# A change to a kernel

A Trainium2 kernel in raw Bass. Each change is traced through the code before it is run; then its result is given, and at the end why.

## The inputs

From the reference program:

~~~python
D_MODEL = 1024
BATCH = 1
SEQ = 256
DEPTH = 1
N_META = 16
S5_GROUP = 16
S5_GROUPS = 32
S5_WIDTH = S5_GROUP * S5_GROUPS
S5_STATE = 64
DT_MIN = 0.001
DT_MAX = 0.1
HG_HEADS = 4
HG_HEAD_DIM = 128
HG_WIDTH = HG_HEADS * HG_HEAD_DIM
CHUNK = 64
N_BRANCH = 2
IN_WIDTH = S5_WIDTH + 4 * HG_WIDTH + N_BRANCH * D_MODEL
IN_SPLITS = (S5_WIDTH, S5_WIDTH + HG_WIDTH, S5_WIDTH + 2 * HG_WIDTH,
             S5_WIDTH + 3 * HG_WIDTH, S5_WIDTH + 4 * HG_WIDTH)
N_EXPERTS = 32
TOP_K = 4
D_EXPERT = D_MODEL
SWIGLU_ALPHA = 1.702
SWIGLU_LIMIT = 7.0
MOE_BLOCK = 256
EPS = 1e-6
kernel_name = "hybrid_s5_hgrn2_moe_meta"
~~~

The reference program's inputs, by name, type and shape:

~~~text
x: float32 [1, 256, 1024]
meta_tokens: float32 [16, 1024]
norm1_gain: float32 [1, 1024]
w_in: float32 [1, 1024, 4608]
s5_lambda_re: float32 [1, 32, 64]
s5_lambda_im: float32 [1, 32, 64]
s5_log_dt: float32 [1, 32]
s5_b_re: float32 [1, 32, 64, 16]
s5_b_im: float32 [1, 32, 64, 16]
s5_c_re: float32 [1, 32, 16, 64]
s5_c_im: float32 [1, 32, 16, 64]
s5_d: float32 [1, 32, 16]
s5_w_glu: float32 [1, 512, 512]
hgrn_lb_logits: float32 [2, 512]
hgrn_norm_gain: float32 [1, 512]
w_branch_s5: float32 [1, 512, 1024]
w_branch_hgrn: float32 [1, 512, 1024]
w_out: float32 [1, 1024, 1024]
norm2_gain: float32 [1, 1024]
w_router: float32 [1, 1024, 32]
b_router: float32 [1, 32]
w_gate_up: float32 [1, 32, 1024, 2048]
b_gate_up: float32 [1, 32, 2048]
w_down: float32 [1, 32, 1024, 1024]
b_down: float32 [1, 32, 1024]
final_norm_gain: float32 [1024]
~~~

## The kernel

This version passes the check below. Parts that the changes do not touch are left out, as marked.

~~~python
from contextlib import ExitStack
import numpy as np
import concourse.bass as bass
from concourse import mybir
F32 = mybir.dt.float32
I32 = mybir.dt.int32
U32 = mybir.dt.uint32
ALU = mybir.AluOpType
ACT = mybir.ActivationFunctionType
AX = mybir.AxisListType.X
P = 128
META, SEQ = 16, 256
TOK = META + SEQ
D = 1024
KD = D // P
W5 = 512
KW = W5 // P
HEADS = 4
STATES = 32 * 64
ST = STATES // P
TT = SEQ // P
E = 32
TOPK = 4
SLOTS = 64
EXTRA = 20
ITEMS = E + EXTRA
UP, DOWN = 4, 2
PIECES = UP + DOWN
PC = 4096
# ... lines 30 to 39 left out
C_ID, C_TRI, C_MASK = 0, P, 2 * P
# ... lines 41 to 43 left out
C_GC = C_IS + SLOTS
C_GB = C_GC + 4
C_PI = C_GB + 2
C_SEL = C_PI + 1
C_ALL = C_SEL + META
def shape_constants():
# ... lines 50 to 66 left out
    c[:, C_SEL:C_SEL + META] = p[:, None] % 32 == np.arange(META)
    return c
def build(nc, a, out):
    with ExitStack() as ctx:
# ... lines 71 to 74 left out
        ringf = sb("ring", [P, RING * PC])
        cst = sb("cst", [P, C_ALL])
        x = sb("x", [P, TT, D])
        mixed = sb("mixed", [P, 14336])
        ones = sb("ones", [P, P])
        prow = sb("prow", [24, P])
        grow1 = sb("grow1", [8, P])
        grow = sb("grow", [2, 4 * P])
# ... lines 83 to 89 stand in the diff
        idx = sb("idx", [1, ITEMS + 4], I32)
        def at(t, lo, *dims):
            n = int(np.prod(dims))
            v = t[:, lo:lo + n]
            if len(dims) == 1:
                return v
            names = "abcd"[:len(dims)]
            return v.rearrange("p (%s) -> p %s" % (" ".join(names), " ".join(names)),
                               **{k: d for k, d in zip(names, dims)})
        gatesf, w_mix = mixed[:, 0:2 * KD * SEQ], mixed[:, 2 * KD * SEQ:14336]
        gates = gatesf.rearrange("p (a b) -> p a b", a=2 * KD)
# ... lines 101 to 106 left out
        ident = cst[:, C_ID:C_ID + P]
# ... lines 108 to 113 left out
        uT = at(ringf, L0 + 2176, KW, TOK)
# ... lines 115 to 118 left out
        blk = at(ringf, L1 + 2048, 4, 4, P)
# ... lines 120 to 123 left out
        xmn = ringf[0:META, 2 * PC:2 * PC + D]
        xm = ringf[0:META, 2 * PC + 1024:2 * PC + 1024 + D]
# ... lines 126 to 128 left out
        NT = TOK
# ... lines 130 to 133 left out
        H0 = B0 + 17 * NT
        xre = [at(ringf, H0 + i * SEQ, SEQ) for i in range(8)]
        xim = [at(ringf, H0 + (8 + i) * SEQ, SEQ) for i in range(8)]
        bre = at(ringf, H0, ST, 16)
        bim = at(ringf, H0 + 256, ST, 16)
        bb = [at(ringf, H0 + 512 + 256 * i, ST, 16) for i in range(4)]
# ... lines 140 to 154 stand in the diff
        st1 = at(ringf, M0 + 3584, KW, P)
        kh = at(ringf, M0 + 4096, KW, 144)
        qk = at(ringf, M0 + 5696, 1024)
        stot = at(ringf, M0 + 6720, 8, P)
        khT = at(ringf, M0 + 7744, KW, P)
        sg = at(ringf, M0 + 8720, KW, SEQ)
        osg = at(ringf, M0 + 9744, KW, SEQ)
        eb = at(ringf, M0 + 9744, 1024)
        kc = at(ringf, M0 + 10768, 1024)
        dec = [at(ringf, M0 + 4672, 1024), at(ringf, 2 * PC + 3072, 1024)]
        tmpl = at(rout, 512, 8, 64)
        khTm = rout[0:META, 0:W5]
        o2 = at(w_mix, 0, 1024)
        yh = at(w_mix, 0, KW, SEQ)
        orn = at(w_mix, 1024, 1024)
# ... lines 170 to 181 left out
        bgu = at(mixed, 4096, 512)
# ... lines 183 to 191 left out
        ohb = cst[:, C_MASK + 640:C_MASK + 640 + SLOTS]
        fgain = ringf[:, HOME[2] * PC:HOME[2] * PC + D]
        gain1, gain2, gain_x = pcol[:, 0:8], pcol[:, 8:16], pcol[:, 32:40]
        ps = [ctx.enter_context(nc.psum_tensor(f"ps{i}", [P, 512], F32)) for i in range(8)]
# ... lines 196 to 207 left out
        half = rout[0:1, 636:638]
        slT = rout[0:E, 640:640 + SEQ]
        wtT = rout[0:E, 896:896 + SEQ]
        islot = at(rout, 1152, TT, ITEMS + 2)
        iwt = at(rout, 1264, TT, ITEMS + 2)
        slot, wt = ([table[:, t, 0:E] for t in range(TT)] for table in (islot, iwt))
# ... lines 214 to 220 stand in the diff
                    gelu_in gelu_sig g5_ready glu_mm glu_sig q_sig og_sig logf
                    kq_ready kc_ready og_gated c_ready decay_in decay_out level_in level_mm level_used diag_mm
                    eb_out kh_in kh_exp kh_ready kh_turned khT_ready st_mm st1_ready stot_ready
# ... lines 224 to 230 stand in the diff
                    acol dch ach w_gate w_up ohb_ready h_turned hT_ready w_pickw var_in root_out""".split():
            s[n] = sem(n)
# ... lines 233 to 240 left out
        NG = len(GROUPS)
        V_GROUP = 3
# ... lines 243 to 249 stand in the diff
                q.dma_start(home(place).rearrange("p (a n) -> p a n", a=1), gu_d[:, bass.ds(e * (UP // 2) + i // 2, 1), i % 2, :])\
                    .then_inc(landed[place], 16)
# ... lines 252 to 254 left out
        def load_pair(q, e, r):
            i, place = r % PIECES, r % PLACES
            src = gu2_d[:, bass.ds(e * (UP // 2) + i // 2, 1), :] if i < UP else dn2_d[:, bass.ds(e, 1), :]
            q.dma_start(home(place, 2).rearrange("p (a n) -> p a n", a=1), src).then_inc(landed[place], 16)
# ... lines 259 to 273 left out
        def _(sp):
            for t in range(TT):
                sp.dma_start(x[:, t, :], x_d[:, t, :]).then_inc(s["xload%d" % t], 16)
            for n in range(NG):
# ... lines 278 to 281 left out
                if n == 0:
                    sp.dma_start(bre, a["s5_b_re"].rearrange("l (i g) p h -> (g p) (l i) h", g=2)).then_inc(s["bload"], 16)
                    sp.dma_start(bim, a["s5_b_im"].rearrange("l (i g) p h -> (g p) (l i) h", g=2)).then_inc(s["bload"], 16)
# ... lines 285 to 294 left out
            sp.wait_ge(s["o_mm"], 1)
            for r in (0, 1, 2):
# ... lines 297 to 303 stand in the diff
            sp.wait_ge(s["br_mm"], 16)
            sp.dma_start(wrt, a["w_router"].rearrange("l (k p) n -> p (l k) n", p=P)).then_inc(s["router_w"], 16)
            sp.dma_start(brt, a["b_router"].to_broadcast([P, E])).then_inc(s["router_b"], 16)
            for g in range(4):
                b, h = g // 2, g % 2
                sp.dma_start(bgu[E * g:E * (g + 1), :].rearrange("p (c x) -> p c x", x=8),
                             a["b_gate_up"].rearrange("l e (c h x) -> (l e) c h x", h=2, x=8)[:, 64 * b:64 * b + 64, h, :])\
                    .then_inc(s["expert_rows"], 16)
            load_piece(sp, 0, 5)
            sp.wait_ge(s["ysl_ready"], 1)
            for h in range(2):
                sp.dma_start(ysl[SLOTS * h:SLOTS * h + E, :],
# ... lines 316 to 341 left out
            sp.dma_start(fgain, a["final_norm_gain"].rearrange("(o n) -> o n", o=1).to_broadcast([P, D])).then_inc(s["lastgain"], 16)
# ... lines 343 to 347 left out
        def _(pool):
            nc.gpsimd.memset(ones[:, :], 1.0).then_inc(s["ones_set"], 1)
            pr = lambda n, k: a[n].rearrange("l (k p) -> (l k) p", p=P)
            pool.dma_start(xm[:, :], a["meta_tokens"]).then_inc(s["meta"], 16)
            pool.dma_start(prow[0:8, :], pr("norm2_gain", 8)).then_inc(s["rows"], 16)
            pool.dma_start(prow[8:16, :], pr("hgrn_lb_logits", 8)).then_inc(s["rows"], 16)
# ... lines 354 to 359 stand in the diff
            def link(ins):
                n_ach[0] += 1
                ins.then_inc(s["ach"], 1)
                act.wait_ge(s["ach"], n_ach[0])
            def f(o, i, fn, **k):
                return nc.scalar.activation(o, i, fn, **k)
            act.dma_start(small[0:ST, 0:2], a["s5_log_dt"].rearrange("l (i g) -> (l i) g", g=2)).then_inc(s["s5rows"], 16)
            act.dma_start(cst[:, 0:P], a["shape_consts"][:, 0:P]).then_inc(s["ident_in"], 16)
# ... lines 368 to 370 left out
            act.dma_start(cst[:, P:C_ALL], a["shape_consts"][:, P:C_ALL]).then_inc(s["consts"], 16)
            def root(n, v):
                act.wait_ge(s["var_in"], n)
                f(v, v, ACT.Sqrt).then_inc(s["root_out"], 1)
# ... lines 375 to 378 left out
            mean_root(small[:, 4:5], P).then_inc(s["root_out"], 1)
            act.wait_ge(s["xload1"], 16)
            link(f(xsq[1], x[:, 1, :], ACT.Square, accum_out=small[:, 5:6]))
            mean_root(small[:, 5:6], P).then_inc(s["root_out"], 1)
            act.wait_ge(s["meta"], 16)
            link(f(xmn, xm[:, :], ACT.Square, accum_out=small[0:META, 8:9]))
            mean_root(small[0:META, 8:9], META).then_inc(s["root_out"], 1)
# ... lines 386 to 389 left out
            f(s5c[:, 0, :], s5w[:, 3, :], ACT.Exp).then_inc(s["s5r_exp"], 1)
            act.wait_ge(s["s5r_ang"], 1)
            f(s5w[:, 6, :], s5c[:, 1, :], ACT.Sin, scale=TWO_PI).then_inc(s["s5r_sin"], 1)
            f(s5w[:, 7, :], s5c[:, 1, :], ACT.Sin, scale=TWO_PI / 2).then_inc(s["s5r_sin"], 1)
            def turns_of(i):
# ... lines 395 to 397 left out
                f(rnd[i % 2], turns[i % 2], ACT.Identity, bias=zero_c[:, 3:4]).then_inc(s["ph"], 1)
            def sines_of(i):
# ... lines 400 to 406 left out
                f(cosT[i % 2], absf, ACT.Sin, scale=-TWO_PI, bias=zero_c[:, 1:2]).then_inc(s["sines"], 1)
            n_proj = [0]
            def proj_copy(dst, rows=P):
# ... lines 410 to 412 left out
                f(dst, ps[n % 2][0:rows, 0:dst.free_size()], ACT.Copy).then_inc(s["proj_free"], 1)
            dsts = [uT[:, m, :] for m in range(4)]
            dsts += [kT[:, m, :] for m in range(4)] + [qT[:, m, :] for m in range(4)]
            dsts += [v_a[:, 0, :], v_a[:, 1, :], v_parts] + [ogT[:, 0, :], (v_m[:, :], META)]
            dsts += [ogT[:, m, :] for m in range(1, 4)]
            dsts += [gates[:, m, :] for m in range(16)]
            def next_proj(n=1):
                for _ in range(n):
                    d = dsts.pop(0)
                    proj_copy(*d) if isinstance(d, tuple) else proj_copy(d)
            next_proj()
            act.wait_ge(s["s5cols_ready"], 1)
# ... lines 425 to 432 stand in the diff
                    last = f(cz[:, c, :, g * 64:(g + 1) * 64], cn[:, c], ACT.Identity,
                             scale=cst[:, C_GC + 2 * c + g:C_GC + 2 * c + g + 1])
            last.then_inc(s["c_ready"], 1)
            next_proj()
            for i in range(ST):
                before, after = LOOP_TILES[i // 2]
                if i % 2 == 0:
                    next_proj(LOOP_TILES[i // 2 - 1][1] if i >= 2 else 0)
                else:
                    next_proj()
# ... lines 443 to 453 left out
                if i == ST - 2:
                    act.wait_ge(s["acol"], 1)
# ... lines 456 to 467 left out
            f(kT[:, :, 0:META], kT[:, :, 0:META], ACT.Identity, scale=-1.0, bias=ones[:, 0:1]).then_inc(s["kc_ready"], 1)
# ... lines 469 to 477 left out
            f(yt, yt, ACT.Sigmoid, scale=GELU_C).then_inc(s["gelu_sig"], 1)
# ... lines 479 to 489 left out
            for n in range(4, len(LEVELS)):
                decay_exp(n)
                next_proj()
            while dsts:
                next_proj()
            act.wait_ge(s["proj_free"], len(PROJ))
            for b in range(4):
                f(gates[:, 4 * b:4 * b + 4, :], gates[:, 4 * b:4 * b + 4, :], ACT.Sigmoid).then_inc(s["gate_sig"], 1)
# ... lines 498 to 505 stand in the diff
                    .then_inc(s["sumT_ready"], 1)
            def normed(t):
                act.wait_ge(s["inv_ready"], t + 1)
                f(x2[:, t, :], x[:, t, :], ACT.Identity, scale=small[:, 34 + t:35 + t]).then_inc(s["x2_ready"], 1)
            lay_sum(1, 0, 0, 4, 4)
            root(2, small[:, 32:33])
# ... lines 512 to 516 left out
            root(3, small[:, 33:34])
            normed(1)
            act.wait_ge(s["logits_in"], TT)
            for t in range(TT):
                f(ex[t], lg[t], ACT.Exp, bias=nmx[t]).then_inc(s["exped"], 1)
# ... lines 522 to 526 left out
            act.wait_ge(s["count_ready"], 1)
            n_items = act.value_load(idx[0:1, ITEMS:ITEMS + 1], min_val=E, max_val=ITEMS)
            def combine_parts(w):
                act.wait_ge(s["ct_mm"], w + 1)
                f(ctr, ps[3][:, 0:SEQ], ACT.Copy).then_inc(s["ct_ready"], 1)
            combine_parts(0)
            last_item = act.value_load(idx[0:1, ITEMS + 1:ITEMS + 2], min_val=E - 1, max_val=ITEMS - 1)
            with act.Fori(0, last_item) as w:
                act.wait_ge(s["gate_in"], w + 1)
                f(sgm, gt, ACT.Sigmoid, scale=1.702).then_inc(s["gate_sg"], 1)
# ... lines 537 to 541 left out
            f(sgm, gt, ACT.Sigmoid, scale=1.702).then_inc(s["gate_sg"], 1)
# ... lines 543 to 547 left out
            for t in range(TT):
                act.wait_ge(s["last_sum"], t + 1)
                link(f(squares, x[:, t, :], ACT.Square, accum_out=small[:, 40 + t:41 + t]))
                f(small[:, 40 + t:41 + t], small[:, 40 + t:41 + t], ACT.Sqrt, scale=1.0 / D, bias=zero_c[:, 2:3])\
                    .then_inc(s["root_out"], 1)
        @block.tensor
        def _(pe):
            def mm(o, l, r, start, stop):
                return nc.tensor.matmul(o, l, r, start=start, stop=stop, skip_group_check=True)
            def tr(o, i, n=P):
                return nc.tensor.transpose(o, i, ident[0:n, 0:n])
            def keep_warm(n, bank=2):
                for _ in range(n):
                    mm(ps[bank][:, 0:P], ones[:, :], ones[:, :], True, True)
            pe.wait_ge(s["ones_set"], 1)
            keep_warm(14, 7)
# ... lines 564 to 578 stand in the diff
            for j in range(3):
                last = tr(ps[4][:, j * ST:(j + 1) * ST], s5r[:, j, :], ST)
            last.then_inc(s["s5rows_turned"], 1)
            n_proj = [0]
            def proj_tile(n, m):
                q = n_proj[0]
                n_proj[0] += 1
                if (n, m) == SUM_PARTS:
                    pe.wait_ge(s["proj_free"], PROJ.index((V_GROUP, 2)) + 1)
                    mm(ps[q % 2][0:META, :], cst[:, C_SEL:C_SEL + META], v_parts, True, True).then_inc(s["proj"], 1)
# ... lines 589 to 592 left out
                if q >= 2:
                    pe.wait_ge(s["proj_free"], q - 1)
                for k in range(KD):
                    if g == V_GROUP and m == 2:
                        last = mm(ps[q % 2][32 * (k % 4):32 * (k % 4 + 1), :], xnT[:, k, 0:32], win[n % 2][:, k, :],
                                  k < 4, k >= 4)
                    elif g == V_GROUP:
                        lo, hi = ((META, META + P), (META + P, TOK))[m]
                        last = mm(ps[q % 2][0:hi - lo, :], xnT[:, k, lo:hi], win[n % 2][:, k, :], k == 0, k == KD - 1)
                    else:
                        lo = 0 if g in (0, 2) else META
                        last = mm(ps[q % 2][:, 0:TOK - lo], win[n % 2][:, k, m * P:(m + 1) * P], xnT[:, k, lo:TOK],
# ... lines 605 to 618 stand in the diff
                if t == 0:
                    pe.wait_ge(s["c_laid"], 1)
                for c in range(2):
                    for j in range(4):
                        r = 32 * j
                        o = ps[6 + t // 2][r:r + 32, (t % 2) * SEQ:(t % 2 + 1) * SEQ]
                        last = mm(o, blk[:, 2 + c, t, r:r + 32], (xre, xim)[c][(4 * t + j) % 8], c == 0, c == 1)
                last.then_inc(s["ysum"], 1)
            tiles = list(PROJ)
            def project(n=1):
                for _ in range(n):
                    proj_tile(*tiles.pop(0))
            pe.wait_ge(s["xnT_ready"], 1)
            project()
            pe.wait_ge(s["rows"], 64)
            pe.wait_ge(s["grow_in"], 16)
            pe.wait_ge(s["gain1_ready"], 1)
            tr(ps[6][:, 8:32], prow[:, :], 24)
            for j in range(4):
# ... lines 638 to 644 stand in the diff
                    last = tr(ps[2 + c][:, t * P:(t + 1) * P], bz[:, c, t, :])
            last.then_inc(s["b_turned"], 1)
            project()
# ... lines 648 to 651 left out
            for c in range(2):
                for t in range(4):
                    last = tr(ps[6 + c][:, t * P:(t + 1) * P], cz[:, c, t, :])
            last.then_inc(s["c_turned"], 1)
            for p in range(ST // 2):
                project(LOOP_TILES[p][0])
# ... lines 658 to 693 left out
            project()
# ... lines 695 to 701 left out
            project()
            level(3)
            project()
            level(4)
            project()
            level(5)
            pe.wait_ge(s["glu_sig"], 1)
# ... lines 709 to 714 stand in the diff
            project(2)
            pe.wait_ge(s["qe_ready"], 1)
            pe.wait_ge(s["st1_ready"], 1)
            pe.wait_ge(s["stot_ready"], 1)
            for h in range(HEADS):
                for c in range(TT):
                    j = 2 * h + c
                    o = ps[4 + j // 4][:, (j % 4) * P:(j % 4 + 1) * P]
# ... lines 723 to 756 stand in the diff
                        pe.wait_ge(s["mrg_ready"], k // 2 + 1)
                    last = mm(ps[bank][:, 0:hi - lo], mrg[:, k, t * P:(t + 1) * P], w_out[:, k, lo:hi], k == 0, k == KD - 1)
                last.then_inc(s["wo_mm"], 1)
            def turn_sum(n, t, lo, hi, bank):
                pe.wait_ge(s["mixed"], n)
                for k in range(lo, hi):
                    last = tr(ps[bank][:, (k - lo) * P:(k - lo + 1) * P], x[:, t, k * P:(k + 1) * P])
                last.then_inc(s["sum_turned"], 1)
            def logits(t, lo, hi, ready):
                pe.wait_ge(s["sumT_ready"], ready)
                for k in range(lo, hi):
                    last = mm(ps[(1, 5)[t]][:, 0:E], sumT[:, k, t * P:(t + 1) * P], wrt[:, k, :], k == 0, k == KD - 1)
# ... lines 769 to 781 left out
            pe.wait_ge(s["wrt_ready"], 1)
# ... lines 783 to 788 left out
            mm(ps[1][:, 64:64 + E], tri, mask[0], True, True).then_inc(s["rank_mm"], 1)
            turn_sum(5, 1, 6, 8, 4)
            logits(1, 4, 6, 4)
            keep_warm(1)
            logits(1, 6, 8, 5).then_inc(s["logit_mm"], 1)
            pe.wait_ge(s["first_picks"], 1)
            pe.wait_ge(s["x2_ready"], 1)
            gather_part(0)
            keep_warm(4)
            pe.wait_ge(s["mask_ready"], 2)
            mm(ps[5][:, 64:64 + E], tri, mask[1], True, False)
            mm(ps[5][:, 64:64 + E], ones[:, :], mask[0], False, True).then_inc(s["rank_mm"], 1)
            for t in range(TT):
                last = mm(ps[3][0:E, 0:1], mask[t], ones[:, 0:1], t == 0, t == TT - 1)
            last.then_inc(s["rank_mm"], 1)
            keep_warm(4)
# ... lines 805 to 811 stand in the diff
                    tr(ps[7][0:E, t * P:(t + 1) * P], slot[t])
                    last = tr(ps[7][0:E, (2 + t) * P:(3 + t) * P], wt[t])
                last.then_inc(s["tr_mm"], 1)
                pe.wait_ge(s["cnt_ready"], 1)
                mm(ps[3][0:E, 1:2], tri[0:E, 0:E], cx, True, True)
                mm(ps[3][0:1, 2:3], ones[0:E, 0:1], cx, True, True).then_inc(s["start_mm"], 1)
            def further_items():
                pe.wait_ge(s["oh_ready"], 1)
                further = oh[:, E:ITEMS]
                for t in range(TT):
                    o = ps[6][:, P * t:P * (t + 1)]
                    mm(o[:, 0:EXTRA], slT[:, t * P:(t + 1) * P], further, True, False)
                    mm(o[:, 0:EXTRA], neg, ohc, False, True)
                    mm(o[:, 64:64 + EXTRA], wtT[:, t * P:(t + 1) * P], further, True, True)
                mm(ps[7][0:1, 0:EXTRA], cst[0:E, C_PI:C_PI + 1], further, True, True).then_inc(s["item_mm"], 1)
# ... lines 827 to 833 left out
            def turn_gathered(w, bank):
                pe.wait_ge(s["xgs_ready"], w + 1)
                for j in range(4):
                    last = tr(ps[bank][:, j * P:(j + 1) * P], xgS.rearrange("p (c j) -> p j c", j=4)[:, j, :])
                last.then_inc(s["xg_turned"], 1)
            def turn_last(w1):
                pe.wait_ge(s["w_pickw"], w1)
                for t in range(TT):
                    last = tr(ps[3][:, t * P:(t + 1) * P], pickw[:, t, :, :].rearrange("p a b -> p (a b)"))
                last.then_inc(s["ct_mm"], 1)
            def add_last(w):
# ... lines 845 to 847 left out
                for t, sm in ((0, "comb0"), (1, "comb1")):
                    for b in range(2):
# ... lines 850 to 857 stand in the diff
                on = (lambda v: v) if q is None else pe.snap
                def place(i):
                    r = m * PIECES + i
                    count = landing(r, q, last_round)
                    if count is not None:
# ... lines 863 to 874 stand in the diff
                        for b in range(2):
                            for h in range(2):
                                last = mm(ps[b][SLOTS * h:SLOTS * (h + 1), :], xgT[:, i % 2, j, i // 2, :], piece[:, j, b, h, :, :],
# ... lines 878 to 907 left out
            pe.wait_ge(s["count_ready"], 1)
# ... lines 909 to 917 left out
        def _(dve):
            n_dch = [0]
            V = nc.vector
            def link(ins):
                n_dch[0] += 1
                ins.then_inc(s["dch"], 1)
                dve.wait_ge(s["dch"], n_dch[0])
            def tt(o, i0, i1, op):
                return V.tensor_tensor(out=o, in0=i0, in1=i1, op=op)
            def ts(o, i, s1, s2, op0, op1=None):
                return V.tensor_scalar(o, i, s1, s2, op0, op1) if op1 is not None else V.tensor_scalar(o, i, s1, None, op0)
            def stt(o, i0, sc, i1, op0, op1):
                return V.scalar_tensor_tensor(out=o, in0=i0, scalar=sc, in1=i1, op0=op0, op1=op1)
            def wide(col, n):
                return col.unsqueeze(2).to_broadcast([col.shape[0], col.shape[1], n])
            MU, AD, SU = ALU.mult, ALU.add, ALU.subtract
            V.memset(zero_c[:, 0:1], 0.0)
# ... lines 935 to 959 stand in the diff
            tt(xnT[:, :, 0:META], ps[5][:, 0:KD * META].rearrange("p (a n) -> p a n", a=KD), wide(gain1, META), MU)\
                .then_inc(s["xnT_ready"], 1)
            C = lambda j: s5w[:, j, :]
            lam_re, lam_im, dt_c, real, angle, whole, sine, half_sine, den_c = (C(j) for j in range(9))
            size, turn, co_re, co_im = (s5c[:, j, :] for j in range(4))
# ... lines 965 to 968 left out
            link(ts(whole, angle, float(1 / (2 * np.pi)), MAGIC, MU, AD))
            link(ts(whole, whole, MAGIC, None, SU))
# ... lines 971 to 976 left out
            ts(turn, turn, -0.5, None, ALU.max).then_inc(s["s5r_ang"], 1)
# ... lines 978 to 986 left out
            link(stt(half_sine, half_sine, -2.0, size, MU, AD))
            link(ts(half_sine, half_sine, -1.0, None, AD))
# ... lines 989 to 992 left out
            tt(co_re, co_re, real, AD)
            link(tt(co_im, co_im, angle, SU))
            tt(co_re, co_re, den_c, MU)
            tt(co_im, co_im, den_c, MU).then_inc(s["s5cols_ready"], 1)
# ... lines 997 to 1018 stand in the diff
                return n_dch[0]
            def after(n):
                dve.wait_ge(s["dch"], n)
            def fraction(i):
                dve.wait_ge(s["ph"], i + 1)
# ... lines 1024 to 1030 stand in the diff
            last.then_inc(s["b_laid"], 1)
            fraction(1)
            z = slice(META, TOK)
            for i in range(ST):
                re, im = ps[2 + 2 * (i % 2)][:, 0:TOK], ps[3 + 2 * (i % 2)][:, 0:TOK]
# ... lines 1036 to 1066 left out
                tt(xim[i % 8], rot[1][:, z], rot[3][:, z], AD).then_inc(s["xs5"], 1)
# ... lines 1068 to 1074 left out
            dve.wait_ge(s["ones_set"], 1)
# ... lines 1076 to 1085 left out
            def level_decay(n):
# ... lines 1087 to 1091 left out
                tt(d[:, :, m:2 * m], b[:, :, m:2 * m], mid, SU).then_inc(s["decay_in"], 1)
# ... lines 1093 to 1130 left out
            tt(kh[:, :, META:META + P], kh[:, :, META:META + P], kc3[:, :, 0:P], MU).then_inc(s["kh_ready"], 1)
# ... lines 1132 to 1166 left out
            for h in range(HEADS):
                last = stt(st1[:, h, :], st0[:, h, :], eb[:, h * SEQ + P - 1:h * SEQ + P], ps[7][:, h * P:(h + 1) * P], MU, AD)
            last.then_inc(s["st1_ready"], 1)
            for b in range(2):
                dve.wait_ge(s["o2_ready"], b + 1)
                last = tt(orn[:, 512 * b:512 * b + 512], ps[4 + b][:, :],
                          ogT[:, 2 * b:2 * b + 2, :].rearrange("p a b -> p (a b)"), MU)
            last.then_inc(s["og_used"], 1)
            def merge(br, b):
                dve.wait_ge(s["gate_sig"], 2 * br + 2)
                dve.wait_ge(s["br_mm"], 8 * br + 2 * b + 2)
# ... lines 1178 to 1193 stand in the diff
                link(merge(1, b))
                tt(mrg[:, 2 * b:2 * b + 2, :], mrg[:, 2 * b:2 * b + 2, :], gates[:, KD + 2 * b:KD + 2 * b + 2, :], AD)\
# ... lines 1196 to 1198 left out
            V.memset(neg, -float(SLOTS))
# ... lines 1200 to 1202 left out
            V.tensor_copy(oh[:, 0:E], ident[0:E, 0:E])
            for g in range(1, 4):
                V.tensor_copy(oh_up[g - 1][:, 0:E], ident[E * g:E * (g + 1), E * g:E * (g + 1)])
# ... lines 1206 to 1210 left out
            expert_of(0).then_inc(s["ohb_ready"], 1)
            def add_mixers(n, t, lo, hi, bank):
                dve.wait_ge(s["wo_mm"], n)
                tt(x[:, t, lo:hi], ps[bank][:, 0:hi - lo], x[:, t, lo:hi], AD).then_inc(s["mixed"], 1)
            def second_norm(t):
                link(V.tensor_tensor_reduce(x2[:, t, :], x[:, t, :], x[:, t, :], 1.0, 0.0, MU, AD, small[:, 32 + t:33 + t]))
                ts(small[:, 32 + t:33 + t], small[:, 32 + t:33 + t], 1.0 / D, EPS, MU, AD).then_inc(s["var_in"], 1)
            def inverse(t):
                dve.wait_ge(s["root_out"], 4 + t)
                V.reciprocal(small[:, 34 + t:35 + t], small[:, 32 + t:33 + t]).then_inc(s["inv_ready"], 1)
            def chosen(t):
                dve.wait_ge(s["inv_ready"], t + 1)
# ... lines 1223 to 1229 left out
                V.tensor_reduce(mask[t], hit.rearrange("p k e -> p e k"), AX, AD).then_inc(s["mask_ready"], 1)
                ts(nmx[t], mx[t][:, 0:1], -1.0, None, MU).then_inc(s["logits_in"], 1)
# ... lines 1232 to 1240 left out
            tt(wrt, wrt, wide(gain2, E), MU).then_inc(s["wrt_ready"], 1)
# ... lines 1242 to 1244 left out
            dve.wait_ge(s["mixed"], 2)
# ... lines 1246 to 1251 left out
            dve.wait_ge(s["mixed"], 5)
# ... lines 1253 to 1256 left out
            pick_part(0, 0).then_inc(s["first_picks"], 1)
# ... lines 1258 to 1279 left out
            def take_gathered(w, bank):
                dve.wait_ge(s["xg_turned"], w + 1)
                tt(xgT.rearrange("p b j h n -> p (b j h) n"), ps[bank][:, :].rearrange("p (a n) -> p a n", a=KD),
                   wide(gain_x, SLOTS), MU).then_inc(s["xg_ready"], 1)
# ... lines 1284 to 1302 left out
            ts(idx[0:1, ITEMS:ITEMS + 1], half[:, 0:1], float(ROUND), float(E), MU, AD).then_inc(s["count_ready"], 1)
# ... lines 1304 to 1314 left out
            V.tensor_copy(wtT, ps[7][0:E, SEQ:2 * SEQ]).then_inc(s["oh_ready"], 1)
# ... lines 1316 to 1330 left out
            def one_item(w, more=True):
# ... lines 1332 to 1342 left out
                stt(up, up, 1.0, gt, AD, MU).then_inc(s["w_up"], 1)
# ... lines 1344 to 1357 left out
                if more:
                    dve.wait_ge(s["ohb_used"], w + 1)
                    expert_of(w + 1).then_inc(s["ohb_ready"], 1)
# ... lines 1361 to 1371 left out
            for t in range(TT):
                dve.wait_ge(s["root_out"], 6 + t)
                link(V.reciprocal(small[:, 42 + t:43 + t], small[:, 40 + t:41 + t]))
                stt(x2[:, t, :], x[:, t, :], small[:, 42 + t:43 + t], fgain, MU, MU).then_inc(s["w_last"], 1)
# ... lines 1376 to 1393 left out
~~~

## The check

Each version is built for the chip and then run in the instruction-level simulator with its race detector on. The run must end, and the outputs must be finite and agree with the reference within bounds. A version can fail by a data race, a semaphore race, a deadlock, NaN or inf, wrong values, a read of memory that it has not written, or a refusal by the build. The simulator fills memory that was never written with NaN and refuses most reads of bytes that still belong to an earlier tile.

## Change 1, to the kernel above

~~~diff
--- before.py
+++ after.py
@@ -83,7 +83,6 @@
         pcol = sb("pcol", [P, 40])
         s5c = sb("s5c", [P, 4, ST])
         small = sb("small", [P, 64])
-        rms = small[:, 48:64]
         zero_c = sb("zero_c", [P, 4])
         rout = sb("rout", [P, 1400])
         ix = sb("ix", [P, TT, 8], U32)
@@ -140,15 +139,15 @@
         bz = at(ringf, H0 + 1536, 2, 4, P)
         cn = at(ringf, H0 + 2560, 2, 4, 64)
         cz = at(ringf, H0 + 3072, 2, 4, P)
+        uR = at(ringf, H0 + 6144, KW, TOK)
         xsq = [at(ringf, H0 + 4096, D), at(ringf, H0 + 1536, D)]
-        dgx = [at(ringf, H0 + 5120 + P * i, P) for i in range(TT)]
-        dgm = ringf[0:META, H0 + 5376:H0 + 5376 + META]
+        xs = [at(ringf, H0 + 4096, D), at(ringf, H0 + 5120, D)]
         v_parts = xsq[0][:, 0:W5]
         M0 = B0
         y5 = at(ringf, M0, KW, SEQ)
         yt = at(ringf, M0 + 1024, KW, SEQ)
         qe = at(ringf, M0 + 1024, 1024)
-        dgs = at(ringf, M0 + 1024, 1024)
+        oms = at(ringf, M0 + 1024, 1024)
         g5 = at(ringf, M0 + 2048, KW, SEQ)
         bc = at(ringf, M0 + 3072, 1024)
         st0 = at(ringf, M0 + 3072, KW, P)
@@ -214,7 +213,7 @@
         s = {}
         for n in """consts xload0 xload1 meta rows ident_in gain1_in gain1_turned gain1_ready s5rows bload cload glu_w branch5_w branchh_w out_w expert_rows
                     router_w router_b lastgain win0 win1 out_stored
-                    ones_set xs_ready turned_x xnT_ready turned_m
+                    ones_set u_moved xs_ready turned_x xnT_ready turned_m
                     rows_turned s5rows_turned s5cols_ready s5r_exp s5r_ang s5r_sin s5r_v
                     bz_ready b_turned b_laid c_turned c_laid
                     proj proj_free bu bu_free ph rounded sines xs5 ysum
@@ -224,7 +223,7 @@
                     qe_ready o_mm o2_ready ms_mm yh_ready y5_ready gate_sig br_mm mrg_ready wo_mm
                     x2_ready logit_mm logits_in exped mask_ready
                     rank_mm slot_ready tr_mm cnt_ready start_mm oh_ready item_mm idx_ready
-                    rms_out pcol_in inv_m xm_ready ohb_used mixed sum_turned sumT_ready wrt_ready inv_ready count_ready og_used first_slots first_picks diag_ready inv_mm
+                    rms_out pcol_in inv_m xm_ready ohb_used mixed sum_turned sumT_ready wrt_ready inv_ready count_ready og_used first_picks
                     pick_ready gathered xg_ready gate_in gate_sg h_done
                     ct_mm ct_ready ysl_ready comb0 comb1 added1 piece_used w_last xgs_ready xg_turned
                     grow_in down_bias last_sum
@@ -243,7 +242,7 @@
         SUM_PARTS = (NG, 0)
         PROJ = [(n, m) for n in range(NG) for m in range(3 if GROUPS[n] == V_GROUP else 4)]
         PROJ.insert(PROJ.index((V_GROUP + 1, 1)), SUM_PARTS)
-        LOOP_TILES = [(2, 1), (2, 1), (2, 1), (1, 2), (2, 1), (2, 1), (2, 1), (2, 0)]
+        LOOP_TILES = [(3, 1), (2, 1), (2, 1), (1, 2), (2, 1), (2, 1), (2, 1), (2, 0)]
         def load_piece(q, e, r):
             i, place = r % PIECES, r % PLACES
             if i < UP:
@@ -297,7 +296,7 @@
                 load_piece(sp, 0, r)
             sp.wait_ge(s["og_used"], 1)
             load_piece(sp, 1, 7)
-            sp.wait_ge(s["inv_mm"], 1)
+            sp.wait_ge(s["yh_ready"], 2)
             sp.wait_ge(s["br_mm"], 8)
             for r in (3, 4):
                 load_piece(sp, 0, r)
@@ -354,6 +353,12 @@
             pool.dma_start(prow[16:20, :], pr("hgrn_norm_gain", 4)).then_inc(s["rows"], 16)
             pool.dma_start(grow[:, :], a["norm2_gain"].rearrange("l (i c) -> (l i) c", c=4 * P)).then_inc(s["grow_in"], 16)
             pool.dma_start(prow[20:24, :], a["s5_d"].rearrange("l (k g) h -> (l k) (g h)", k=4)).then_inc(s["rows"], 16)
+            for m in range(KW):
+                pool.wait_ge(s["proj_free"], m + 1)
+                if m:
+                    pool.wait_ge(s["u_moved"], 32 * m)
+                for h in range(2):
+                    pool.dma_start(uR[64 * h:64 * (h + 1), m, :], uT[64 * (1 - h):64 * (2 - h), m, :]).then_inc(s["u_moved"], 16)
         @block.scalar
         def _(act):
             n_ach = [0]
@@ -425,8 +430,8 @@
             act.wait_ge(s["consts"], 16)
             turns_of(0)
             turns_of(1)
-            next_proj(2)
             sines_of(0)
+            next_proj()
             act.wait_ge(s["cload"], 32)
             for c in range(2):
                 for g in range(2):
@@ -498,8 +503,10 @@
             act.wait_ge(s["o_mm"], 1)
             for b in range(2):
                 f(o2[:, 512 * b:512 * b + 512], ps[4 + b][:, :], ACT.Square).then_inc(s["o2_ready"], 1)
-            act.wait_ge(s["ms_mm"], 1)
-            f(rms[:, 0:8], ps[7][:, 0:8], ACT.Sqrt, scale=1.0 / P, bias=zero_c[:, 2:3]).then_inc(s["rms_out"], 1)
+            for b in range(2):
+                act.wait_ge(s["ms_mm"], b + 1)
+                f(oms[:, 512 * b:512 * b + 512], ps[6 + b][:, :], ACT.Sqrt, scale=1.0 / P, bias=zero_c[:, 2:3])\
+                    .then_inc(s["rms_out"], 1)
             def lay_sum(n, t, lo, hi, bank):
                 act.wait_ge(s["sum_turned"], n)
                 f(sumT[:, lo:hi, t * P:(t + 1) * P], ps[bank][:, 0:(hi - lo) * P].rearrange("p (a n) -> p a n", a=hi - lo), ACT.Copy)\
@@ -564,15 +571,14 @@
             pe.wait_ge(s["ident_in"], 16)
             pe.wait_ge(s["gain1_in"], 16)
             tr(ps[6][:, 0:8], grow1[:, :], 8).then_inc(s["gain1_turned"], 1)
-            keep_warm(6, 7)
             for t in range(TT):
                 pe.wait_ge(s["xs_ready"], t + 1)
                 for k in range(KD):
-                    last = mm(ps[2 * t + k // 4][:, (k % 4) * P:(k % 4 + 1) * P], x[:, t, k * P:(k + 1) * P], dgx[t], True, True)
+                    last = tr(ps[2 * t + k // 4][:, (k % 4) * P:(k % 4 + 1) * P], xs[t][:, k * P:(k + 1) * P])
                 last.then_inc(s["turned_x"], 1)
             pe.wait_ge(s["xm_ready"], 1)
             for k in range(KD):
-                last = mm(ps[5][:, k * META:(k + 1) * META], xm[:, k * P:(k + 1) * P], dgm, True, True)
+                last = tr(ps[5][:, k * META:(k + 1) * META], xmn[:, k * P:(k + 1) * P], META)
             last.then_inc(s["turned_m"], 1)
             pe.wait_ge(s["s5rows"], 48)
             pe.wait_ge(s["s5r_exp"], 1)
@@ -605,14 +611,15 @@
                                   k == 0, k == KD - 1)
                 last.then_inc(s["proj"], 1)
             def bu(p):
+                pe.wait_ge(s["u_moved"], 32 * (p // 2 + 1))
                 if p >= 1:
                     pe.wait_ge(s["bu_free"], 2 * p)
-                pe.wait_ge(s["proj_free"], p // 2 + 1)
                 for c in range(2):
                     for j in range(2):
                         i = 2 * p + j
-                        r = 32 * (i % 4)
-                        last = mm(ps[2 + 2 * j + c][:, 0:TOK], blk[r:r + 32, c, i // 4, :], uT[r:r + 32, i // 4, :], True, True)
+                        r = 32 * ((i + 2 * c) % 4)
+                        last = mm(ps[2 + 2 * j + c][:, 0:TOK], blk[r:r + 32, c, i // 4, :], (uT, uR)[c][r:r + 32, i // 4, :],
+                                  True, True)
                 last.then_inc(s["bu"], 1)
             def y_of(t):
                 pe.wait_ge(s["xs5"], 4 * t + 4)
@@ -638,7 +645,7 @@
                 last = tr(ps[6][:, 32 + 2 * j:34 + 2 * j], grow[:, :].rearrange("p (c j) -> p j c", j=4)[:, j, :], 2)
             last.then_inc(s["rows_turned"], 1)
             project()
-            project()
+            pe.wait_ge(s["consts"], 16)
             pe.wait_ge(s["bz_ready"], 1)
             for c in range(2):
                 for t in range(4):
@@ -709,6 +716,8 @@
             for h in range(HEADS):
                 hs = slice(h * P, (h + 1) * P)
                 mm(ps[6][:, hs], khTm[:, hs], v_m[:, hs], h == 0, h == 3)
+            for h in range(HEADS):
+                hs = slice(h * P, (h + 1) * P)
                 last = mm(ps[7][:, hs], khT[:, h, :], v_a[:, 0, hs], h == 0, h == 3)
             last.then_inc(s["st_mm"], 1)
             level(6)
@@ -723,34 +732,27 @@
                     mm(o, (st0, st1)[c][:, h, :], qe[:, j * P:(j + 1) * P], j % 4 == 0, False)
                     last = mm(o, v_a[:, c, h * P:(h + 1) * P], stot[:, j, :], False, j % 4 == 3)
             last.then_inc(s["o_mm"], 1)
-            def branch(br, b):
+            def branch(br, m):
                 w, y = ((w_b5, y5), (w_bh, yh))[br]
-                for j in range(2):
-                    m = 2 * b + j
-                    for k in range(KW):
-                        last = mm(ps[4 * br + b][:, j * SEQ:(j + 1) * SEQ], w[:, k, m * P:(m + 1) * P], y[:, k, :],
-                                  k == 0 and j == 0, k == KW - 1)
-                    last.then_inc(s["br_mm"], 1)
+                b, j = m // 2, m % 2
+                for k in range(KW):
+                    last = mm(ps[4 * br + b][:, j * SEQ:(j + 1) * SEQ], w[:, k, m * P:(m + 1) * P], y[:, k, :],
+                              k == 0 and j == 0, k == KW - 1)
+                last.then_inc(s["br_mm"], 1)
             pe.wait_ge(s["branch5_w"], 16)
             pe.wait_ge(s["y5_ready"], 1)
             pe.wait_ge(s["proj_free"], len(PROJ))
             pe.wait_ge(s["level_used"], 7)
             branch(0, 0)
             pe.wait_ge(s["o2_ready"], 2)
-            for j in range(8):
-                last = mm(ps[7][:, j:j + 1], o2[:, j * P:(j + 1) * P], ones[:, 0:1], j == 0, j == 7)
-            last.then_inc(s["ms_mm"], 1)
-            branch(0, 1)
-            pe.wait_ge(s["diag_ready"], 1)
             for b in range(2):
-                last = mm(ps[6 + b][:, :], ones[:, :], dgs[:, 512 * b:512 * b + 512], True, True)
-            last.then_inc(s["inv_mm"], 1)
-            branch(0, 2)
-            branch(0, 3)
+                mm(ps[6 + b][:, :], ones[:, :], o2[:, 512 * b:512 * b + 512], True, True).then_inc(s["ms_mm"], 1)
+            for m in range(1, KD):
+                branch(0, m)
             pe.wait_ge(s["branchh_w"], 16)
             pe.wait_ge(s["yh_ready"], 2)
-            for b in range(4):
-                branch(1, b)
+            for m in range(KD):
+                branch(1, m)
             def times_w_out(t, lo, hi, bank):
                 for k in range(KD):
                     if t == 0 and lo == 0 and k % 2 == 0:
@@ -805,7 +807,6 @@
             pe.wait_ge(s["pick_ready"], 1)
             pe.wait_ge(s["x2_ready"], 2)
             gather_part(1).then_inc(s["gathered"], 1)
-            keep_warm(4)
             def slots_in_rows():
                 pe.wait_ge(s["slot_ready"], 1)
                 for t in range(TT):
@@ -850,8 +851,16 @@
                         hs = slice(SLOTS * b, SLOTS * (b + 1))
                         last = mm(ps[(6, 4)[t] + b][:, :], ctr[hs, t * P:(t + 1) * P], ysl[hs, :], True, True)
                     last.then_inc(s[sm], 1)
+            def add_bias(w):
+                pe.wait_ge(s["ohb_ready"], w + 1)
+                for b in range(2):
+                    for h in range(2):
+                        rows = slice(E * (2 * b + h), E * (2 * b + h + 1))
+                        last = mm(ps[b][SLOTS * h:SLOTS * (h + 1), :], ohb[rows, :], bgu[rows, :], True, False)
+                last.then_inc(s["ohb_used"], 1)
+            pe.wait_ge(s["expert_rows"], 64)
+            add_bias(0)
             turn_gathered(0, 7)
-            pe.wait_ge(s["expert_rows"], 64)
             def item(m, q=None, last_round=False):
                 w = m if q is None else pe.snap(q * ROUND + m)
                 last_item = last_round and m == HEAD + ROUND - 1
@@ -863,12 +872,8 @@
                         pe.wait_ge(landed[r % PLACES], count)
                     return home(r % PLACES)
                 pe.wait_ge(s["xg_ready"], w + 1)
-                pe.wait_ge(s["ohb_ready"], w + 1)
-                for b in range(2):
-                    for h in range(2):
-                        rows = slice(E * (2 * b + h), E * (2 * b + h + 1))
-                        last = mm(ps[b][SLOTS * h:SLOTS * (h + 1), :], ohb[rows, :], bgu[rows, :], True, False)
-                last.then_inc(s["ohb_used"], 1)
+                if m > 0:
+                    add_bias(w)
                 for i in range(UP):
                     piece = place(i).rearrange("p (j b c h x) -> p j b h c x", j=2, b=2, h=2, x=8)
                     for j in range(2):
@@ -935,25 +940,24 @@
             V.memset(zero_c[:, 2:3], EPS)
             V.memset(zero_c[:, 3:4], MAGIC)
             link(V.memset(zero_c[:, 1:2], float(np.float32(np.pi / 2))))
-            def unit(n, v, inv, dst, eye):
+            def scaled(n, v, inv, dst, src):
                 dve.wait_ge(s["root_out"], n)
                 link(V.reciprocal(inv, v))
-                return ts(dst, eye, inv, None, MU)
+                return ts(dst, src, inv, None, MU)
             def lay_turned(t, b):
                 dve.wait_ge(s["turned_x"], t + 1)
                 tt(xnT[:, 4 * b:4 * b + 4, META + t * P:META + (t + 1) * P],
                    ps[2 * t + b][:, :].rearrange("p (a n) -> p a n", a=4), wide(gain1[:, 4 * b:4 * b + 4], P), MU)
             dve.wait_ge(s["xload0"], 16)
             V.tensor_tensor_reduce(xsq[0], x[:, 0, :], x[:, 0, :], 1.0, 0.0, MU, AD, small[:, 4:5]).then_inc(s["var_in"], 1)
-            dve.wait_ge(s["ident_in"], 16)
-            unit(1, small[:, 4:5], small[:, 6:7], dgx[0], ident).then_inc(s["xs_ready"], 1)
+            scaled(1, small[:, 4:5], small[:, 6:7], xs[0], x[:, 0, :]).then_inc(s["xs_ready"], 1)
             dve.wait_ge(s["gain1_turned"], 1)
             V.tensor_copy(gain1, ps[6][:, 0:8]).then_inc(s["gain1_ready"], 1)
             dve.wait_ge(s["gain1_ready"], 1)
+            scaled(2, small[:, 5:6], small[:, 7:8], xs[1], x[:, 1, :]).then_inc(s["xs_ready"], 1)
             lay_turned(0, 0)
-            unit(2, small[:, 5:6], small[:, 7:8], dgx[1], ident).then_inc(s["xs_ready"], 1)
+            scaled(3, small[0:META, 8:9], small[0:META, 9:10], xmn, xm).then_inc(s["xm_ready"], 1)
             lay_turned(0, 1)
-            unit(3, small[0:META, 8:9], small[0:META, 9:10], dgm, ident[0:META, 0:META]).then_inc(s["xm_ready"], 1)
             lay_turned(1, 0)
             lay_turned(1, 1)
             dve.wait_ge(s["turned_m"], 1)
@@ -997,22 +1001,6 @@
             dve.wait_ge(s["rows_turned"], 1)
             V.tensor_copy(pcol[:, 8:40], ps[6][:, 8:40]).then_inc(s["pcol_in"], 1)
             dve.wait_ge(s["s5cols_ready"], 1)
-            dve.wait_ge(s["bload"], 32)
-            dve.wait_ge(s["consts"], 16)
-            cr, ci = wide(s5c[:, 2, :], 16), wide(s5c[:, 3, :], 16)
-            tt(bb[0], bre, cr, MU)
-            tt(bb[1], bim, ci, MU)
-            tt(bb[2], bre, ci, MU)
-            link(tt(bb[3], bim, cr, MU))
-            tt(bb[0], bb[0], bb[1], SU)
-            link(tt(bb[2], bb[2], bb[3], AD))
-            for c in range(2):
-                for g in range(2):
-                    o = bz[:, c, :, :].rearrange("p t (i g h) -> p (t i) g h", i=4, g=2)[:, :, g, :]
-                    last = ts(o, bb[2 * c], cst[:, C_GB + g:C_GB + g + 1], None, MU)
-            last.then_inc(s["bz_ready"], 1)
-            dve.wait_ge(s["pcol_in"], 1)
-            tt(small[:, 16:20], pcol[:, 20:24], pcol[:, 16:20], SU).then_inc(s["acol"], 1)
             def mark(ins):
                 n_dch[0] += 1
                 ins.then_inc(s["dch"], 1)
@@ -1024,7 +1012,25 @@
                 if i >= 2:
                     dve.wait_ge(s["sines"], i - 1)
                 stt(frac[i % 2], rnd[i % 2], MAGIC, turns[i % 2], SU, SU).then_inc(s["rounded"], 1)
+            dve.wait_ge(s["bload"], 32)
+            dve.wait_ge(s["consts"], 16)
+            cr, ci = wide(s5c[:, 2, :], 16), wide(s5c[:, 3, :], 16)
+            tt(bb[0], bre, cr, MU)
+            tt(bb[1], bim, ci, MU)
+            tt(bb[2], bre, ci, MU)
+            link(tt(bb[3], bim, cr, MU))
             fraction(0)
+            tt(bb[0], bb[0], bb[1], SU)
+            link(tt(bb[2], bb[2], bb[3], AD))
+            for g in range(2):
+                keep = cst[:, C_GB + g:C_GB + g + 1]
+                ts(bz[:, 0, :, :].rearrange("p t (i g h) -> p (t i) g h", i=4, g=2)[:, :, g, :], bb[0], keep, None, MU)
+                for e in range(2):
+                    last = ts(bz[:, 1, :, :].rearrange("p t (e i g h) -> p t e i g h", e=2, i=2, g=2)[:, :, 1 - e, :, g, :],
+                              bb[2].rearrange("p (t e i) h -> p t e i h", e=2, i=2)[:, :, e, :, :], keep, None, MU)
+            last.then_inc(s["bz_ready"], 1)
+            dve.wait_ge(s["pcol_in"], 1)
+            tt(small[:, 16:20], pcol[:, 20:24], pcol[:, 16:20], SU).then_inc(s["acol"], 1)
             dve.wait_ge(s["b_turned"], 1)
             for c in range(2):
                 last = V.tensor_copy(blk[:, c, :, :], ps[2 + c][:, :].rearrange("p (a n) -> p a n", a=4))
@@ -1178,16 +1184,14 @@
                 return tt((mrg[:, 2 * b:2 * b + 2, :], gates[:, KD + 2 * b:KD + 2 * b + 2, :])[br],
                           ps[4 * br + b][:, :].rearrange("p (a n) -> p a n", a=2),
                           gates[:, br * KD + 2 * b:br * KD + 2 * b + 2, :], MU)
-            link(merge(0, 0))
-            dve.wait_ge(s["rms_out"], 1)
-            link(V.reciprocal(rms[:, 8:16], rms[:, 0:8]))
-            tt(dgs.rearrange("p (a n) -> p a n", a=8), wide(rms[:, 8:16], P), ident.unsqueeze(1).to_broadcast([P, 8, P]), MU)\
-                .then_inc(s["diag_ready"], 1)
+            for b in range(2):
+                root = oms[:, 512 * b:512 * b + 512]
+                dve.wait_ge(s["rms_out"], b + 1)
+                link(V.reciprocal(root, root))
+                tt(yh[:, 2 * b:2 * b + 2, :].rearrange("p a n -> p (a n)"), orn[:, 512 * b:512 * b + 512], root, MU)\
+                    .then_inc(s["yh_ready"], 1)
+            merge(0, 0)
             merge(0, 1)
-            dve.wait_ge(s["inv_mm"], 1)
-            for b in range(2):
-                tt(yh[:, 2 * b:2 * b + 2, :], orn[:, 512 * b:512 * b + 512].rearrange("p (a n) -> p a n", a=2),
-                   ps[6 + b][:, :].rearrange("p (a n) -> p a n", a=2), MU).then_inc(s["yh_ready"], 1)
             for b in range(2, 4):
                 merge(0, b)
             for b in range(4):
~~~

### Trace

1. Hunks in order.
 - `rms` view dropped.
 - `dgx`, `dgm` and `dgs` go; `uR` (H0+6144), `xs` (H0+4096, H0+5120) and `oms` (M0+1024) arrive.
 - Semaphore `u_moved` is added; `first_slots`, `diag_ready`, `inv_mm` go.
 - `LOOP_TILES[0]` becomes (3, 1).
 - SP waits `yh_ready` 2 in place of `inv_mm`.
 - Pool gets eight copies uT to uR.
 - ACT: `sines_of(0)` precedes one `next_proj()` (was two before it).
 - ACT: rms becomes two Sqrt reads of ps[6], ps[7] into `oms`.
 - PE: real transposes of `xs` and `xmn`, six warm-up matmuls gone.
 - `bu`: imaginary half reads `uR` in a shifted row group, waiting `u_moved`.
 - PE: one `project()` replaced by a `consts` wait.
 - State matmuls for ps[6] and ps[7] split into two loops.
 - `branch` is per m, and the mean square becomes ones × o2.
 - A `keep_warm(4)` goes; `add_bias(0)` is hoisted ahead of item 0.
 - DVE: `scaled` for `unit`, `fraction(0)` moved up, bz for c = 1 permuted, yh without diagonals.

2. Addresses. H0 = B0 + 17·272 = B0+4624, and M0 = B0. `xre`/`xim` end at H0+4096. `xs` covers H0+4096..6144, `uR` H0+6144..7232, that is M0+10768..11856. So `uR` lies on `kc` (M0+10768..11792), plus 64 new columns at the end. Can `kc` be written while `uR` is read? The printed work on kT for `kc_ready` follows the ACT loop, and the DVE reads the last bu bank in its loop before its later work. The only matmuls on `uR` are those of `bu`. The line defining B0 and the owner of the 64 columns are left out; nothing printed claims them.

3. Norm input. `xs[0]` is `xsq[0]`: the DVE's reduce writes it, ACT takes `var_in`, and `scaled` waits `root_out` 1, so the reduce has completed. `xs[1]` spans 5120..6144, apart from `xsq[1]` at 1536..2560. `xmn` is first ACT's Square output; `link` precedes root 3, and the DVE waits `root_out` 3 before writing it. PE waits `xs_ready` 1, 2 and `xm_ready`. The moved `scaled(2)` and `scaled(3)` wait only on ACT, which needs x and meta. Does dropping the DVE's `ident_in` wait leave a later ident read open? PE waits `ident_in` before the matmul behind `gain1_turned`, and the DVE waits that; closed.

4. `u_moved`. At m = 0, Pool waits `proj_free` 1, then issues two copies of 16. At m = 1 it waits 32 before more are issued, and at m = 3 it waits 96. PE waits 32, 32, 64, 64, ..., 128 for p = 0..7. The Trainium skill's DMA page warns of two in-flight transfers sharing one semaphore, where a count can be met by the other's early increments. Here every wait is the full total of the copies up to its m, and Pool issues the later ones only after waiting for that total, so no partial count serves. `dsts` starts with the four uT tiles, so `proj_free` m+1 covers uT[m], and the u_moved chain also replaces the removed wait.

5. Values of `bu`. For tile i the old row was 32·(i%4). bz c = 1 sends half e to 1−e, moving rows by 64: i = 0 goes to row 64, i = 2 to row 0, i = 15 (row 96) to row 32. The formula 32·((i+2)%4) gives 64, 0, 32. `uR[0:64] = uT[64:128]` and the reverse, so uR row 64 holds uT row 0. Operands of one matmul start at the same partition. Within a call the four row groups are distinct and go to four distinct banks (2, 3, 4, 5), so no two row tiles share a bank. The view pieces are [128, 4, 2, 16] on both sides; g and e cover all 128 columns.

6. Deadlock early? DVE's `fraction(0)` needs `ph` 1, from `turns_of(0)`, which needs only `s5cols_ready` and consts. Before it the DVE needs `rows_turned`, issued after PE's project q = 0, which has no wait. ACT `sines_of(0)` needs `rounded` 1: given. Then its second copy needs PE q = 1, which precedes the `bz_ready` wait. PE q = 2 after `b_turned` needs `proj_free` 1. ACT's third copy follows `c_ready`. In the loop, `project(3)` takes q = 3, 4, 5, needing frees 2, 3, 4. Old: q = 4, 5 after four tiles, needing 3, 4. PE and ACT both count three tiles before the loop, and ACT's unpacked `before` feeds lines left out. The fourth copy is the printed `else: next_proj()` at i = 1; q = 3 supplies its tile. Nothing printed blocks.

7. Fused norm. ACT squares ps[4], ps[5] into o2 and PE waits `o2_ready` 2. ps[6], ps[7] were last used by states; PE has waited `st1_ready`. ones × o2 sums each column over 128 partitions, spread to all rows; 512 fp32 fits one bank. `oms` equals `qe`, last read under `o_mm`, which ACT waited. DVE waits `rms_out` b+1, reciprocates in place with `link`, and that wait also covers the earlier orn writes on the same in-order engine. yh block b overlies o2 block b; PE read that block before `ms_mm` b+1, which ACT waited. Columns agree with the old product.

8. Banks after it. `branch(1, m)` writes ps[4..7] after `yh_ready` 2, which follows both orn reads of ps[4], ps[5] and both ACT reads of ps[6], ps[7]. `branch(0, m)` uses ps[0..3], k = 0 and j = 0 starting the bank and j = 1 overwriting clear bits. `merge` waits 2, 4, 6, 8, then 10 upward. SP's pieces 3, 4 wait `br_mm` 8 and `yh_ready` 2, so y5 and oms are finished. The unlinked `merge(0, b)` results are read after `link(merge(1, b))`. The split state loops only reorder writes to separate banks.

9. `add_bias(0)`. It now writes ps[0], ps[1] before `xgs_ready` and `xg_ready`, waiting `expert_rows` 64 and `ohb_ready` 1. Is something there still unread? ps[1] held logits and ranks for t = 0; PE has waited `pick_ready`, past the DVE picks. ps[0] was last printed for branches and possibly the w_out sums; `mixed` 5 covers those. The gather's bank is in left-out lines. Between its two parts, `keep_warm(4)` restarts bank 2 and other matmuls start banks 5 and 3, so it cannot be 2, 3 or 5. Whether it is ps[0] is not printed. Later printed matmuls before item 0, `add_bias(0)` apart, use 7, not 0 or 1. `ohb_used` still counts w+1; item 0 skips the call, m > 0 repeats it after `xg_ready`.

10. Names: no printed line still uses `rms`, `dgs`, `inv_mm` or `diag_ready`. Growth is within the ring, so no space sum is called for.

11. No fault follows from the printed lines. The riskiest new access is `add_bias(0)` writing ps[0] and ps[1] early; for ps[1] the `pick_ready` wait closes it, and for ps[0] the rest hangs on the unseen gather bank. The yh-over-o2 overlay is closed by `act.wait_ge(s["ms_mm"], b + 1)`. A pass is expected; a bank race at the gather is the first alternative, a stall in the tile counts the second.

Verdict before the run: it passes the check (chance of passing: 75 in 100).

### Result

The version passed the check.

## Why change 1 passed

A near version was refused by the build:

~~~text
AssertionError: tensor_scalar partition size mismatch: AP[0] has 128 partitions, AP[1] has 1 partitions
  line 1395, in kernel: build(nc, views, out)
  line 922, in build: @block.vector
  line 1301, in _: link(ts(half[:, 0:1], ps[3][0:1, 2:3], 1.0 / ROUND, 0.4, MU, AD))
  line 933, in ts: return V.tensor_scalar(o, i, s1, s2, op0, op1) if op1 is not None else V.tensor_scalar(o, i, s1, None, op0)
~~~

From that version to this one:

~~~diff
--- before.py
+++ after.py
@@ -1186,8 +1186,8 @@
                           gates[:, br * KD + 2 * b:br * KD + 2 * b + 2, :], MU)
             for b in range(2):
-                half = oms[:, 512 * b:512 * b + 512]
+                root = oms[:, 512 * b:512 * b + 512]
                 dve.wait_ge(s["rms_out"], b + 1)
-                link(V.reciprocal(half, half))
-                tt(yh[:, 2 * b:2 * b + 2, :].rearrange("p a n -> p (a n)"), orn[:, 512 * b:512 * b + 512], half, MU)\
+                link(V.reciprocal(root, root))
+                tt(yh[:, 2 * b:2 * b + 2, :].rearrange("p a n -> p (a n)"), orn[:, 512 * b:512 * b + 512], root, MU)\
                     .then_inc(s["yh_ready"], 1)
             merge(0, 0)
~~~

The place where it could most easily have broken is a Python name in the Vector engine's new normalisation loop. This version binds the `oms` slice to a name used nowhere else in the printed lines of that function: `root = oms[:, 512 * b:512 * b + 512]`. ACT's `def root(n, v)` lies in another function, so it is untouched.

The near version called that slice `half`. The outer kernel already has `half = rout[0:1, 636:638]`, one partition and two columns. Python makes any name assigned in a function local to the whole function, so every later use of `half` in the Vector function meant the last `oms` slice, [128, 512]. The later line `link(ts(half[:, 0:1], ps[3][0:1, 2:3], ...))` then paired a 128-partition output with a one-partition input. The message says exactly this: "AP[0] has 128 partitions, AP[1] has 1 partitions". The renamed lines are the only difference shown.

With `root`, that line reaches the one-partition `half` again, as does `ts(idx[0:1, ITEMS:ITEMS + 1], half[:, 0:1], ...)`. The rule comes from Python scoping in the code and from the message's partition check.

On a chip. No chip run of this version is shown, and a pass in the simulator leaves that open.

The trace in hindsight. The forecast was right, but the trace missed the decisive name. Step 10 covered only removed names ("no printed line still uses `rms`, `dgs`") and never asked whether the new local `root` hides an outer one.

Step 6 is false in "project q = 0, which has no wait": `pe.wait_ge(s["xnT_ready"], 1)` stands directly before it. The DVE raises that earlier, so no stall follows. Its "needs only `s5cols_ready` and consts" also leaves out the `next_proj()` that ACT runs before those two waits, whose tile is that same q = 0. The other recounted numbers hold: `uR` ends at H0+7232, the `bu` rows are 64, 0 and 32, and the `u_moved` waits run 32 to 128.

Steps 2, 6 and 9 rested on left-out lines: the owner of the 64 columns, the ACT loop's copies and the gather bank. The pass settles those doubts for the simulator only.

To carry over. When a change introduces a local name inside an engine's function, check that name against outer names which the same function reads later, since a Python assignment rebinds it for the whole function.
